# A change to a kernel

A Trainium2 kernel in raw Bass. Each change is traced through the code before it is run; then its result is given, and at the end why.

## The inputs

From the reference program:

~~~python
D_MODEL = 1024
BATCH = 1
SEQ = 1024
DEPTH = 2
DEC_BATCH = 1
DEC_SEQ = 64
PAST_LEN = 512
CHUNK = 64
QBLOCK = 128
N_BRANCH = 3
BRANCH_W = D_MODEL // 2
H_RET = 4
DV_RET = BRANCH_W // H_RET
DK_RET = DV_RET // 2
ROPE_BASE = 10000.0
H_FOX = 8
HD_FOX = BRANCH_W // H_FOX
H_GDN = 4
DK_GDN = BRANCH_W // H_GDN
DV_GDN = BRANCH_W // H_GDN
CONV_W = 4
CONV_CH = 2 * H_GDN * DK_GDN + H_GDN * DV_GDN
NORM_EPS = 1e-6
IN_SPLITS = (H_RET * DK_RET, H_RET * DK_RET, H_RET * DV_RET, BRANCH_W,
             H_FOX * HD_FOX, H_FOX * HD_FOX, H_FOX * HD_FOX, H_FOX, BRANCH_W,
             H_GDN * DK_GDN, H_GDN * DK_GDN, H_GDN * DV_GDN, H_GDN, H_GDN, BRANCH_W,
             N_BRANCH * D_MODEL)
IN_W = sum(IN_SPLITS)
kernel_name = 'hybrid_stream_encoder_step'
_drawn_inputs = setup_inputs
def setup_inputs(seed: int = 0) -> dict:
    key = jax.random.key(seed)
    ks = jax.random.split(key, 24)
    f32 = jnp.float32
    def nrm(k, shape, s):
        return jax.random.normal(k, shape, f32) * s
    dt = jnp.exp(jax.random.uniform(ks[15], (DEPTH, H_GDN), f32, np.log(1e-3), np.log(1e-1)))
    return {
        'x_prompt': nrm(ks[0], (BATCH, SEQ, D_MODEL), 1.0),
        'x_sample': nrm(ks[1], (DEC_BATCH, DEC_SEQ, D_MODEL), 1.0),
        'c_prompt': nrm(ks[2], (BATCH, D_MODEL), 1.0),
        'c_sample': nrm(ks[3], (DEC_BATCH, D_MODEL), 1.0),
        'cache_fox_k': nrm(ks[4], (DEPTH, DEC_BATCH, H_FOX, PAST_LEN, HD_FOX), 1.0),
        'cache_fox_v': nrm(ks[5], (DEPTH, DEC_BATCH, H_FOX, PAST_LEN, HD_FOX), 1.0),
        'cache_fox_logf': jax.nn.log_sigmoid(3.0 + nrm(ks[6], (DEPTH, DEC_BATCH, H_FOX, PAST_LEN), 1.0)),
        'state_ret': nrm(ks[7], (DEPTH, DEC_BATCH, H_RET, DK_RET, DV_RET), 1.0),
        'state_gdn': nrm(ks[8], (DEPTH, DEC_BATCH, H_GDN, DK_GDN, DV_GDN), 0.1),
        'state_gdn_conv': nrm(ks[9], (DEPTH, DEC_BATCH, CONV_W - 1, CONV_CH), 1.0),
        'norm_w': 1.0 + nrm(ks[10], (DEPTH, D_MODEL), 0.1),
        'ada_w': nrm(ks[11], (DEPTH, D_MODEL, 3 * D_MODEL), 0.5 * D_MODEL ** -0.5),
        'ada_b': nrm(ks[12], (DEPTH, 3 * D_MODEL), 0.02),
        'w_in': nrm(ks[13], (DEPTH, D_MODEL, IN_W), D_MODEL ** -0.5),
        'fox_f_bias': jax.random.uniform(ks[14], (DEPTH, H_FOX), f32, 1.0, 5.0),
        'gdn_a_log': jnp.log(jax.random.uniform(ks[16], (DEPTH, H_GDN), f32, 1.0, 16.0)),
        'gdn_dt_bias': dt + jnp.log(-jnp.expm1(-dt)),
        'gdn_conv_w': nrm(ks[17], (DEPTH, CONV_W, CONV_CH), CONV_W ** -0.5),
        'ret_norm_w': 1.0 + nrm(ks[18], (DEPTH, BRANCH_W), 0.1),
        'gdn_norm_w': 1.0 + nrm(ks[19], (DEPTH, DV_GDN), 0.1),
        'w_branch': nrm(ks[20], (DEPTH, N_BRANCH, BRANCH_W, D_MODEL), BRANCH_W ** -0.5),
        'w_out': nrm(ks[21], (DEPTH, D_MODEL, D_MODEL), D_MODEL ** -0.5),
        'final_norm_w': 1.0 + nrm(ks[22], (D_MODEL,), 0.1),
    }
def setup_inputs(seed=0):
    import zlib
    import numpy as np
    out = dict(_drawn_inputs(seed))
    spreads = {}
    factors = {'cache_fox_k': 5.094,
     'cache_fox_v': 3.835,
     'cache_fox_logf': 8.0,
     'ret_norm_w': 3.648,
     'gdn_norm_w': 3.593}
    for name, (base, spread) in spreads.items():
        noise = np.random.default_rng([zlib.crc32(name.encode()), seed]).standard_normal(out[name].shape)
        drawn = base * np.exp(spread * noise) if base else spread * noise
        out[name] = jnp.asarray(drawn.astype(out[name].dtype))
    for name, factor in factors.items():
        out[name] = (out[name] * factor).astype(out[name].dtype)
    return out
~~~

## The kernel

This version passes the check below. Parts that the changes do not touch are left out, as marked.

~~~python
from contextlib import ExitStack
import numpy as np
import concourse.bass as bass
from concourse import mybir
F32 = mybir.dt.float32
F32R = mybir.dt.float32r
ALU = mybir.AluOpType
ACT = mybir.ActivationFunctionType
AXX = mybir.AxisListType.X
P = 128
D = 1024
DEPTH = 2
SEQ = 1024
DEC = 64
PAST = 512
TOK = SEQ + DEC
NTILE = SEQ // P + 1
PADTOK = NTILE * P
SEGS = [(0, 364), (364, 364), (728, TOK - 728)]
STREAMS = [(0, 512), (512, 512), (SEQ, DEC)]
KC = D // P
EPS = 1e-6
N_BLOCKS = 77
FKEYS = SEQ + PAST + DEC
# ... lines 25 to 27 left out
PIECES = [(3, 0, SEQ), (UW - DEC, SEQ, DEC)]
RAW_SEGS = [[(3, 0, 364)], [(367, 0, 364)], [(731, 0, SEQ - 728), (UW - DEC, SEQ - 728, DEC)]]
LEVELS = [2, 4, 8, 16, 32, 64]
GAMMA = [1.0 - 2.0 ** (-5.0 - h) for h in range(4)]
# ... lines 32 to 38 stand in the diff
        same = (i[:, None] // (2 * s)) == (i[None, :] // (2 * s))
        lev.append((same & ((i[:, None] // s) % 2 == 0) & ((i[None, :] // s) % 2 == 1)).astype(float))
    causal = np.where(i[None, :] > i[:, None], 1e30, 0.0)
# ... lines 42 to 48 stand in the diff
    ang = (inv.astype(np.float32)[:, None] * pos[None, :]).astype(np.float32)
    cos = np.cos(ang.astype(np.float64))
    sin = np.sin(ang.astype(np.float64))
    rot = np.stack([np.tile(cos, (4, 1)), np.concatenate([-sin, sin, -sin, sin])], axis=1)
    ret = []
    for g in range(2):
        gam = GAMMA[2 * g:2 * g + 2]
        dist = np.abs(i[:, None] - i[None, :])
        seen = (i[:, None] // 64) <= (i[None, :] // 64)
        dt = np.concatenate([np.where(seen, 0.125 * x ** dist, 0.0) for x in gam], axis=1)
        per = np.repeat(gam, 64)
        dq = per[:, None] ** (i[None, :] + 1)
        kd = 0.125 * per[None, :] ** (P - 1 - i)[:, None]
        kds = 0.125 * per[None, :] ** np.maximum(DEC - 1 - i, 0)[:, None]
        dc = np.stack([per ** P, per ** DEC], axis=1)
        ret.append(np.concatenate([dt, dq, kd, kds, dc], axis=1))
    f = np.float32
    return masks.astype(f), rot.astype(f), np.stack(ret).astype(f)
RETC = 2 * P + P + 2 * P + 2
def build(nc, A, O):
    with ExitStack() as ctx:
        def sb(name, shape, dt=F32):
            return ctx.enter_context(nc.sbuf_tensor("sb_" + name, shape, dt))
        sems = []
        def sem(name):
            s = ctx.enter_context(nc.semaphore(name))
            sems.append(s)
            return s
# ... lines 77 to 79 left out
        raw_qk = sb("raw_qk", [P, 2, UW])
        masks = sb("masks", [P, 13, P])
        cT = sb("cT", [P, KC, 2])
        consts = sb("consts", [P, 4])
# ... lines 84 to 90 stand in the diff
        def scratch(name, shape):
            return nc.dram_tensor("scratch_" + name, shape, F32, kind="Internal").ap()
        dx = scratch("x", (KC, P, TOK))
        do = scratch("o", (12, P, TOK))
        dfk = scratch("fcum", (8, FKEYS))
        dg = scratch("g", (4, PADTOK))
        db = scratch("beta", (4, PADTOK))
        slot_loaded = [sem(f"slot_loaded_{i}") for i in range(6)]
# ... lines 99 to 101 left out
        params_loaded = sem("params_loaded")
# ... lines 103 to 108 left out
        proj_done = sem("proj_done")
        evacuated = sem("evacuated")
        bank_ready = sem("bank_ready")
        act_took = sem("act_took")
        dve_took = sem("dve_took")
        stored = sem("stored")
        act_step = sem("act_step")
        dve_step = sem("dve_step")
        squares = sem("squares")
        squares_used = sem("squares_used")
        roots = sem("roots")
# ... lines 120 to 124 left out
        tap_done = sem("tap_done")
        conv_done = sem("conv_done")
        silu_done = sem("silu_done")
        normed = sem("normed")
        decays = sem("decays")
        exps = sem("exps")
        level_mask = sem("level_mask")
        level_x = sem("level_x")
        state_ready = sem("state_ready")
        chain_pe = sem("chain_pe")
        rhs_ready = sem("rhs_ready")
        upd_ready = sem("upd_ready")
        out_pe = sem("out_pe")
# ... lines 138 to 143 stand in the diff
        scaled = sem("scaled")
        gate_pe = sem("gate_pe")
        cleared = sem("cleared")
        nums = [s.num for s in sems]
        clear = range(min(nums), max(nums) + 1)
        assert len(clear) == len(sems)
        def barrier():
            nc.multi_engine_barrier(list(nc.engines), sems_to_clear=clear)
        def ln_chain(eng, ins, count, s):
            count[0] += 1
            ins.then_inc(s, 1)
            eng.wait_ge(s, count[0])
        class Ring:
            def __init__(self, owners, first, banks):
                self.owners, self.first, self.banks = owners, first, banks
            def bank(self, n):
                return self.first + n % self.banks
            def acquire(self, pe, n):
                m = n - self.banks
                if m >= 0 and not isinstance(self.owners[m], str):
                    pe.wait_ge(*self.owners[m])
                elif m >= 0:
                    who = self.owners[m]
                    pe.wait_ge(act_took if who == "act" else dve_took,
                               sum(o == who for o in self.owners[:m + 1]))
# ... lines 169 to 172 left out
        def project(pe, e, first_bank, banks, slot, done=None, src=None, after=None):
            for s, (a, w) in enumerate(SEGS):
                if e + s >= banks:
                    pe.wait_ge(evacuated, e + s - banks + 1)
                for k in range(KC):
                    if after is not None and s == 0:
                        pe.wait_ge(after, k + 1)
                    mm = three(pe, ps[:, first_bank + (e + s) % banks, 0:w], ws[:, slot, 0, k, :],
# ... lines 181 to 190 left out
        def turns(gen, n):
            for _ in range(n):
                next(gen, None)
        def take(act, e, first_bank, banks, dst, func=ACT.Copy):
# ... lines 195 to 197 left out
        def take_into(act, e, s, first_bank, banks, buf):
            act.wait_ge(proj_done, e + 1)
            for u, c, w in RAW_SEGS[s]:
                ins = act.activation(buf[:, u:u + w], ps[:, first_bank + e % banks, c:c + w], ACT.Copy)
            ins.then_inc(evacuated, 1)
        def take_raw(act, e, e0, first_bank, banks):
            x, s = divmod(e - e0, 3)
            take_into(act, e, s, first_bank, banks, raw_qk[:, x, :])
        def split_block(pool, slot, to, n):
            pool.tensor_copy(ws[:, to, 0], wraw[:, slot]).then_inc(split_hi, 1)
            pool.wait_ge(split_hi, n)
            pool.tensor_tensor(ws[:, to, 1], wraw[:, slot], ws[:, to, 0].bitcast(F32), ALU.subtract)\
                .then_inc(split_ready, 1)
        def split_blocks(pool, last_entry):
            nb = len(last_entry)
            for b in range(2, nb + 2):
                pool.wait_ge(proj_done, last_entry[b - 2])
                if b >= nb:
                    pool.wait_ge(slot_loaded[b - nb], 16)
                split_block(pool, b % nb, b % 2, b - 1)
# ... lines 218 to 225 left out
        def sum_features(pe, ring, n, sq):
            for s, (a, w) in enumerate(SEGS):
                ring.acquire(pe, n + s)
                pe.matmul(ps[:, ring.bank(n + s), 0:w], ones, sq[:, a:a + w],
                          start=True, stop=True).then_inc(bank_ready, 1)
# ... lines 231 to 234 left out
        def Q4(ap):
            return ap.rearrange("p (t c) -> p t c", c=P)
        def tiles_of(mask):
            return mask.unsqueeze(1).to_broadcast([P, NTILE, P])
        G3 = [(0, 4), (4, 4), (8, 1)]
# ... lines 240 to 399 left out
                    def link(ins):
                        ln_chain(dve, ins, st, dve_step)
# ... lines 402 to 464 left out
        def root_pair(act, ring, n, r):
            for s, (a, w) in enumerate(SEGS):
                act.wait_ge(bank_ready, n + s + 1)
                act.activation(r[:, a:a + w], ps[:, ring.bank(n + s), 0:w], ACT.Sqrt, bias=eps_c,
                               scale=1.0 / P).then_inc(act_took, 1)
        def finish_head(dve, link, need, raw, r, w_col, z):
            dve.wait_ge(act_took, need)
            link(dve.reciprocal(r, r))
            link(dve.scalar_tensor_tensor(raw, raw, w_col, r, ALU.mult, ALU.mult))
            dve.tensor_tensor(z, z, raw, ALU.mult).then_inc(out_done, 1)
        def retention_group(L, g, ph):
            work = ph.enter_context(nc.sbuf_tensor("sb_ret", [P, 13 * PADTOK + 11 * P + RETC + 8 + 4096], F32))
            def slab(i):
                return work[:, i * PADTOK:(i + 1) * PADTOK]
# ... lines 479 to 611 left out
                    def taken(m):
                        if m < 6:
                            a, w = SEGS[m % 3]
                            take(act, 5 + m, B0, NB, zs[m // 3][:, a:a + w], ACT.Silu)
                        else:
                            take_raw(act, 5 + m, 11, B0, NB)
# ... lines 618 to 629 left out
                    def square(h):
                        act.wait_ge(act_took, 3 * (h + 1))
                        act.activation(sq, raw[h], ACT.Square).then_inc(squares, 1)
# ... lines 633 to 658 left out
                    def link(ins):
                        ln_chain(dve, ins, st, dve_step)
# ... lines 661 to 714 left out
        def fox_group(L, g, ph):
# ... lines 716 to 720 left out
            V = work[:, at:at + 13 * P].rearrange("p (t c) -> p t c", c=P)
# ... lines 722 to 728 left out
            PT = work[:, at:at + 2048].rearrange("p (b c) -> p b c", b=2)
# ... lines 730 to 757 left out
            with nc.Block() as block:
# ... lines 759 to 860 left out
                    def taken(m):
                        if m < 3:
                            a, w = SEGS[m]
                            take(act, 3 + m, B0, NB, zs[:, a:a + w], ACT.Silu)
                        else:
                            take_raw(act, 3 + m, 6, B0, NB)
# ... lines 867 to 877 left out
                def _(dve):
                    st = [0]
                    def link(ins):
                        ln_chain(dve, ins, st, dve_step)
                    def maxima(s):
# ... lines 883 to 890 left out
                        src = ps[0:rows, 2 * (s % 2):2 * (s % 2) + 2, :].rearrange("p b c -> p (b c)")
# ... lines 892 to 917 left out
                    for s, (t, h) in enumerate(steps):
# ... lines 919 to 924 left out
                        for c in range(0, len(blk), 4):
                            part = blk[c:c + 4]
                            n = entry[("p", s, c // 4)]
                            full = sum(1 for b in part if b[1] == P)
                            dve.wait_ge(bank_ready, n + 1)
                            src = ps[:, 4 + n % 2, 0:P * len(part)].rearrange("p (b c) -> p b c", c=P)
                            dst = PT[:, s % 2, P * c:P * (c + len(part))].rearrange("p (b c) -> p b c", c=P)
                            if full:
                                ins = dve.tensor_copy(dst[:, 0:full, 0:rows], src[:, 0:full, 0:rows])
                            else:
                                ins = dve.tensor_copy(dst[0:DEC, 0, 0:rows], src[0:DEC, 0, 0:rows])
                            ins.then_inc(dve_took, 1)
# ... lines 937 to 939 left out
                        link(dve.reciprocal(mx[0:rows, s, 4:5], mx[0:rows, s, 3:4]))
                        n = entry[("v", s)]
                        dve.wait_ge(bank_ready, n + 1)
                        dve.tensor_scalar(otok[0:rows, t % 2, 64 * h:64 * h + 64], ps[0:rows, 4 + n % 2, 0:64],
                                          mx[0:rows, s, 4:5], None, ALU.mult).then_inc(dve_took, 1)
                    keep(8)
                    dve.wait_ge(dve_took, entry[("o", 8)] + 1)
                    dve.wait_ge(evacuated, 6)
# ... lines 948 to 994 stand in the diff
                    for x in range(3):
                        sp.dma_start(ub[x][:, 3 + SEQ:6 + SEQ], row("hist", gi * 3 + x)).then_inc(hist_loaded, 16)
                    sp.dma_start(cw, row("cwT", gi)).then_inc(params_loaded, 16)
                    sp.dma_start(nw, row("gnwT", L)).then_inc(params_loaded, 16)
                    sp.dma_start(Grow, dg[bass.ds(g, 1), :].rearrange("a c -> (a c)").partition_broadcast(P))\
                        .then_inc(params_loaded, 16)
                    sp.dma_start(brow, db[bass.ds(g, 1), :].rearrange("a c -> (a c)").partition_broadcast(P))\
                        .then_inc(params_loaded, 16)
                    with nc.allow_non_contiguous_dma(reason="a small turn of gates"):
                        sp.dma_start(gcol, dg[bass.ds(g, 1), :].rearrange("a (t p) -> (a p) t", p=P))\
                            .then_inc(params_loaded, 16)
                        sp.dma_start(bcol, db[bass.ds(g, 1), :].rearrange("a (t p) -> (a p) t", p=P))\
                            .then_inc(params_loaded, 16)
                    sp.dma_start(S[:, 2, :], row("sgdn", gi)).then_inc(params_loaded, 16)
                    for x in range(3):
                        if x == 2:
                            sp.wait_ge(evacuated, 3)
                        sp.dma_start(row("p_conv", gi * 3 + x), ub[x][:, SEQ:SEQ + 3]).then_inc(stored, 16)
                        sp.dma_start(row("s_conv", gi * 3 + x), ub[x][:, UW - 3:UW]).then_inc(stored, 16)
                    reload_weights(sp, L * N_BLOCKS + 31 + g * 4 + 4, 4)
# ... lines 1015 to 1027 stand in the diff
                        pass
                    fill = blocks(pe, [(3, 1), (6, 2), (9, 3)], B0, NB)
                    def turn(first, src):
                        for n, (t, c) in enumerate(G3):
                            ring.acquire(pe, first + n)
                            for j in range(c):
# ... lines 1034 to 1091 stand in the diff
                        pe.matmul(ps[:, 2, 0:P], Q4(Kd)[:, t, :], Ui, start=True, stop=True)\
# ... lines 1093 to 1103 stand in the diff
                        for u, a, w in ((0, 0, SEQ), (3 + SEQ, SEQ, DEC)):
# ... lines 1105 to 1175 stand in the diff
                    def link(ins):
                        ln_chain(dve, ins, st, dve_step)
                    dve.memset(ub[2][:, 0:3], 0.0).then_inc(cleared, 1)
                    dve.memset(S[:, 1, :], 0.0).then_inc(cleared, 1)
                    dve.memset(qT[:, TOK:PADTOK], 0.0).then_inc(cleared, 1)
                    dve.memset(kT[:, TOK:PADTOK], 0.0).then_inc(cleared, 1)
                    dve.memset(vT[:, TOK:PADTOK], 0.0).then_inc(cleared, 1)
# ... lines 1183 to 1191 stand in the diff
                                                               cw[:, 4 * x + j:4 * x + j + 1], c[:, b:b + w],
# ... lines 1193 to 1265 stand in the diff
                                                 ALU.mult, ALU.add).then_inc(rhs_ready, 1)
                        dve.wait_ge(chain_pe, 3 * i + 2)
                        if i >= 4:
                            dve.wait_ge(out_pe, i - 3)
                        dve.tensor_copy(Ui, ps[:, 1, 0:P]).then_inc(upd_ready, 1)
                        src = S[:, 2 if t == 8 else t % 2, :]
                        dst = S[:, 2 if t == 8 else (t + 1) % 2, :]
                        dve.wait_ge(chain_pe, 3 * i + 3)
                        if t == 8:
# ... lines 1275 to 1284 stand in the diff
            work = ph.enter_context(nc.sbuf_tensor("sb_merged", [P, KC * TOK + TOK], F32))
            mg = work[:, 0:KC * TOK].rearrange("p (k t) -> p k t", k=KC)
            os = ph.enter_context(nc.sbuf_tensor("sb_o_split", [P, 2, 4, TOK], F32R))
            wbs = ph.enter_context(nc.sbuf_tensor("sb_wb_split", [P, 2, 2, 4, P], F32R))
            extra = work[:, KC * TOK:KC * TOK + TOK]
            def gate(u, s):
                if u < 2:
                    return [(raw_qk[:, u, b:b + w], c, w) for b, c, w in RAW_SEGS[s]]
                a, w = SEGS[s]
# ... lines 1294 to 1299 left out
            first = L * N_BLOCKS + 47
            with nc.Block() as block:
                @block.sync
                def _(sp):
                    def load_o(n):
                        for k in range(4):
                            sp.dma_start(os[:, 1, k, :].bitcast(F32), do[4 * n + k]).then_inc(o_loaded, 16)
                    def load_wb(u):
                        sp.dma_start(wb_raw(u), row("wbr", L * NU + u)).then_inc(branch_loaded[u % 4], 16)
                    def load_block(b):
                        sp.dma_start(wraw[:, b % 4], row("wblk", first + b)).then_inc(slot_loaded[b % 4], 16)
# ... lines 1311 to 1501 left out
    for first in (fox, gdn):
# ... lines 1503 to 1528 left out
    masks, rot, retc = shape_constants()
# ... lines 1530 to 1564 left out
    def conv(v):
        return v.reshape(DEPTH, 4, 3, P, 3).transpose(0, 4, 2, 1, 3).reshape(DEPTH, 1, 3, 1536)
# ... lines 1567 to 1573 left out
    return tuple(np.ascontiguousarray(v) for v in out)
~~~

## The check

Each version is built for the chip and then run in the instruction-level simulator with its race detector on. The run must end, and the outputs must be finite and agree with the reference within bounds. A version can fail by a data race, a semaphore race, a deadlock, NaN or inf, wrong values, a read of memory that it has not written, or a refusal by the build. The simulator fills memory that was never written with NaN and refuses most reads of bytes that still belong to an earlier tile.

## Change 1, to the kernel above

~~~diff
--- before.py
+++ after.py
@@ -32,7 +32,7 @@
 def shape_constants():
     i = np.arange(P)
     ident = np.eye(P)
-    incl = (i[:, None] <= i[None, :]).astype(float)
+    future = np.where(i[:, None] > i[None, :], 1e30, 0.0)
     strict = (i[:, None] < i[None, :]).astype(float)
     lev = []
     for s in [1] + LEVELS:
@@ -42,7 +42,7 @@
     swap = np.zeros((P, P))
     for r in range(P):
         swap[(r // 64) * 64 + (r + 32) % 64, r] = 1.0
-    masks = np.stack([ident, np.ones((P, P)), incl, strict, causal, swap] + lev, axis=1)
+    masks = np.stack([ident, np.ones((P, P)), future, strict, causal, swap] + lev, axis=1)
     half = 32
     inv = np.float32(10000.0) ** (-np.arange(half, dtype=np.float32) / np.float32(half))
     pos = np.concatenate([np.arange(SEQ), PAST + np.arange(DEC)]).astype(np.float32)
@@ -84,7 +84,7 @@
         nwT = sb("nwT", [P, KC])
         adab = sb("adab", [P, 24])
         modT = sb("modT", [P, 24, 2])
-        ident, ones, incl, strict = (masks[:, m, :] for m in range(4))
+        ident, ones, future, strict = (masks[:, m, :] for m in range(4))
         causal, swap = masks[:, 4, :], masks[:, 5, :]
         eps_c, l2_c, one_c = consts[:, 0:1], consts[:, 1:2], consts[:, 2:3]
         ps = ctx.enter_context(nc.psum_tensor("ps", [P, 8, 512], F32))
@@ -138,6 +138,8 @@
         out_took = sem("out_took")
         out_done = sem("out_done")
         scores_pe = sem("scores_pe")
+        beta_decay = sem("beta_decay")
+        norm_sums = sem("norm_sums")
         logits = sem("logits")
         probs = sem("probs")
         merged = sem("merged")
@@ -948,47 +950,45 @@
                     dve.tensor_tensor(zs, zs, oo, ALU.mult).then_inc(out_took, 1)
             barrier()
         def delta_group(L, g, ph):
-            work = ph.enter_context(nc.sbuf_tensor("sb_delta", [P, 13 * PADTOK + 1000], F32))
+            work = ph.enter_context(nc.sbuf_tensor("sb_delta", [P, 16 * PADTOK + 1000], F32))
             def slab(i):
                 return work[:, i * PADTOK:(i + 1) * PADTOK]
             ub = [raw_qk[:, 0, :], raw_qk[:, 1, :], work[:, 0:UW]]
             cv = [slab(2), slab(3), slab(4)]
             qT, kT, vT = cv
-            AT = vT
             Grow, brow, E, LT, XT, Kd, Vb = (slab(i) for i in (5, 6, 7, 8, 9, 10, 11))
-            X, T, LM = slab(6), slab(0), slab(1)
+            X, T, LM = brow, slab(0), [slab(1), slab(14)]
+            AT = slab(13)
             sq = [slab(8), slab(9)]
-            rt = [slab(10), slab(11)]
+            rt = [slab(13), slab(14)]
             raw, sqo, ro = slab(8), slab(0), slab(1)
             zs = slab(12)[:, 0:TOK]
-            at = 13 * PADTOK
+            at = 16 * PADTOK
             gcol, bcol, nbg, kdc = (work[:, at + 9 * i:at + 9 * i + 9] for i in range(4))
             at += 36
-            egl = work[:, at:at + 9]
-            at += 9
             cw, nw = work[:, at:at + 12], work[:, at + 12:at + 13]
             at += 13
-            S = work[:, 13 * 0 + at:at + 3 * P].rearrange("p (b c) -> p b c", b=3)
-            R, U = LM[:, 0:4 * P], LM[:, 4 * P:8 * P]
+            S = work[:, at:at + 3 * P].rearrange("p (b c) -> p b c", b=3)
+            R, U = slab(15)[:, 0:4 * P], slab(15)[:, 4 * P:8 * P]
             gi = L * 4 + g
-            owners = ["act"] * 6 + ["dve"] * 12
+            owners = ["act"] * 6 + ["dve"] * 6 + ["act"] * 6
             lev_first = []
-            for i in range(len(LEVELS)):
+            for s in LEVELS:
                 lev_first.append(len(owners))
-                owners += ["act"] * 3 + ["dve"] * (6 if i < len(LEVELS) - 1 else 3)
+                owners += ["act"] * 3 + ["dve"] * (6 if s == 32 else 3)
             norm_first = len(owners)
-            owners += ["act"] * 3
             ring = Ring(owners, 0, 5)
-            B0, NB = 5, 3
+            B0, NB, SUM_BANK = 5, 2, 7
+            CHAIN = [8] + list(range(8))
+            PARTS = [(0, 384), (384, 384), (768, TOK - 768)]
             def taken(who, n):
                 return sum(o == who for o in owners[:n + 1])
             def turned(n):
                 return min(n // 8, 6)
-            def level_out(eng, i, n):
-                if i < 0:
-                    eng.wait_ge(level_x, 1)
-                else:
-                    eng.wait_ge(dve_took, taken("dve", lev_first[i] + 3 + 2 * n + 1))
+            def level_entry(i, n):
+                return lev_first[i] + 3 + (2 * n if LEVELS[i] == 32 else n)
+            step_turns = [5] * 6 + [4] * 3
+            turns_before = [6 + sum(step_turns[:i]) for i in range(10)]
             with nc.Block() as block:
                 @block.sync
                 def _(sp):
@@ -1015,13 +1015,44 @@
                     sp.wait_ge(state_ready, 9)
                     sp.dma_start(row("p_gdn", gi), S[:, 0, :]).then_inc(stored, 16)
                     sp.dma_start(row("s_gdn", gi), S[:, 2, :]).then_inc(stored, 16)
-                    sp.wait_ge(out_done, 1)
-                    sp.dma_start(do[bass.ds(8 + g, 1)].rearrange("a p t -> (a p) t"), zs).then_inc(stored, 16)
-                    sp.wait_ge(stored, 144)
+                    out = do[bass.ds(8 + g, 1)].rearrange("a p t -> (a p) t")
+                    sp.wait_ge(out_done, 2)
+                    sp.dma_start(out[:, 0:768], zs[:, 0:768]).then_inc(stored, 16)
+                    sp.wait_ge(out_done, 3)
+                    sp.dma_start(out[:, 768:TOK], zs[:, 768:TOK]).then_inc(stored, 16)
+                    sp.wait_ge(stored, 160)
                     all_loaded(sp, 4)
                 @block.gpsimd
                 def _(pool):
-                    split_blocks(pool, [3, 6, 9, 12])
+                    pool.wait_ge(params_loaded, 112)
+                    pool.tensor_tensor(Q4(E), Q4(Grow), gcol.unsqueeze(2).to_broadcast([P, NTILE, P]),
+                                       ALU.subtract).then_inc(beta_decay, 1)
+                    pool.tensor_tensor(kdc.unsqueeze(2), Q4(Grow)[:, :, P - 1:P], gcol.unsqueeze(2),
+                                       ALU.subtract)
+                    pool.wait_ge(beta_decay, 1)
+                    pool.tensor_tensor(Q4(E), Q4(E), tiles_of(future), ALU.subtract).then_inc(decays, 1)
+                    pool.tensor_tensor(Q4(brow), Q4(brow), tiles_of(strict), ALU.mult).then_inc(beta_decay, 1)
+                    pool.wait_ge(proj_done, 3)
+                    split_block(pool, 2, 0, 1)
+                    pool.wait_ge(exps, 1)
+                    pool.wait_ge(beta_decay, 2)
+                    pool.tensor_tensor(brow, brow, E, ALU.mult).then_inc(beta_decay, 1)
+                    pool.wait_ge(proj_done, 6)
+                    split_block(pool, 3, 1, 2)
+                    pool.wait_ge(dve_took, 3)
+                    for i in range(len(LEVELS)):
+                        if i >= 2:
+                            pool.wait_ge(bank_ready, lev_first[i - 2] + 3)
+                        pool.tensor_tensor(Q4(LM[i % 2]), Q4(LT), tiles_of(masks[:, 7 + i, :]), ALU.mult)\
+                            .then_inc(level_mask, 1)
+                        if i == 1:
+                            pool.wait_ge(bank_ready, 12)
+                            pool.wait_ge(exps, 3)
+                            pool.tensor_tensor(qT, qT, Grow, ALU.mult).then_inc(decays, 1)
+                    for i in range(2):
+                        pool.wait_ge(slot_loaded[i], 16)
+                        pool.wait_ge(proj_done, 9 + 3 * i)
+                        split_block(pool, i, i, 3 + i)
                 @block.tensor
                 def _(pe):
                     for _ in project(pe, 0, B0, NB, 0):
@@ -1034,58 +1065,73 @@
                                 mm = pe.transpose(ps[:, ring.bank(first + n), P * j:P * j + P],
                                                   Q4(src)[:, t + j, :], ident)
                             mm.then_inc(bank_ready, 1)
-                    def products(first, lhs, rhs, group):
-                        n, (t, c) = group, G3[group]
-                        ring.acquire(pe, first + n)
+                    def products(e, lhs, rhs, n):
+                        t, c = G3[n]
+                        ring.acquire(pe, e)
                         for j in range(c):
-                            mm = pe.matmul(ps[:, ring.bank(first + n), P * j:P * j + P],
+                            mm = pe.matmul(ps[:, ring.bank(e), P * j:P * j + P],
                                            Q4(lhs)[:, t + j, :], Q4(rhs)[:, t + j, :], start=True, stop=True)
                         mm.then_inc(bank_ready, 1)
-                    for x in range(2):
-                        turns(fill, 8)
-                        pe.wait_ge(squares, x + 1)
-                        sum_features(pe, ring, 3 * x, sq[x])
-                    turns(fill, 8)
+                    def part_sums(p):
+                        a, w = PARTS[p]
+                        pe.wait_ge(squares, 3 + p)
+                        if p:
+                            pe.wait_ge(roots, p)
+                        pe.matmul(ps[:, SUM_BANK, 0:w], ones, sqo[:, a:a + w], start=True, stop=True)\
+                            .then_inc(norm_sums, 1)
+                    turns(fill, 4)
+                    pe.wait_ge(squares, 1)
+                    sum_features(pe, ring, 0, sq[1])
+                    turns(fill, 6)
+                    pe.wait_ge(squares, 2)
+                    sum_features(pe, ring, 3, sq[0])
+                    turns(fill, 6)
+                    pe.wait_ge(normed, 1)
+                    for n in range(3):
+                        products(6 + n, kT, kT, n)
+                    turns(fill, 4)
+                    pe.wait_ge(normed, 2)
+                    for n in range(3):
+                        products(9 + n, kT, qT, n)
+                    turns(fill, 4)
+                    turn(12, kT)
                     pe.wait_ge(silu_done, 3)
-                    turn(6, vT)
-                    pe.wait_ge(normed, 2)
-                    turn(9, kT)
-                    for n in range(3):
-                        products(12, kT, kT, n)
-                    for n in range(3):
-                        products(15, kT, qT, n)
+                    turn(15, vT)
                     for i in range(len(LEVELS)):
-                        f = lev_first[i]
                         pe.wait_ge(level_mask, i + 1)
                         for n in range(3):
-                            level_out(pe, i - 1, n)
-                            products(f, LM, X, n)
-                        turns(fill, 2)
+                            if i and LEVELS[i - 1] == 32:
+                                pe.wait_ge(dve_took, taken("dve", level_entry(i - 1, n) + 1))
+                            else:
+                                pe.wait_ge(level_x, 3 * i + n + 1)
+                            products(lev_first[i] + n, LM[i % 2], X, n)
+                        turns(fill, 1)
                         for n in range(3):
-                            pe.wait_ge(act_took, taken("act", f + n))
-                            products(f + 3 + (n if i < len(LEVELS) - 1 else 0), T, XT, n)
-                            if i < len(LEVELS) - 1:
-                                products(f + 4 + n, XT, T, n)
-                        turns(fill, 1)
+                            pe.wait_ge(act_took, taken("act", lev_first[i] + n))
+                            products(level_entry(i, n), T, XT, n)
+                            if LEVELS[i] == 32:
+                                products(level_entry(i, n) + 1, XT, T, n)
                     pe.wait_ge(act_took, taken("act", norm_first - 1))
                     pe.wait_ge(dve_took, taken("dve", norm_first - 1))
-                    pe.wait_ge(decays, 3)
-                    for i, t in enumerate([8] + list(range(8))):
+                    pe.wait_ge(decays, 2)
+                    for i, t in enumerate(CHAIN):
                         src = S[:, 2 if t == 8 else t % 2, :]
                         if i:
                             pe.wait_ge(state_ready, i)
                         else:
                             pe.wait_ge(params_loaded, 112)
-                        pe.wait_ge(cleared, 6)
+                            pe.wait_ge(cleared, 6)
                         pe.matmul(ps[:, 0, 0:P], Q4(kT)[:, t, :], src, start=True, stop=True)\
                             .then_inc(chain_pe, 1)
-                        turns(fill, 1)
+                        turns(fill, 2)
                         pe.wait_ge(rhs_ready, i + 1)
                         pe.matmul(ps[:, 1, 0:P], Q4(XT)[:, t, :], R[:, P * (i % 4):P * (i % 4) + P],
                                   start=True, stop=True).then_inc(chain_pe, 1)
                         if i >= 2:
                             pe.wait_ge(out_took, i - 1)
                         pe.matmul(ps[:, 3 + i % 2, 0:P], src, Q4(qT)[:, t, :], start=True, stop=False)
+                        if i in (5, 8):
+                            part_sums(i // 7)
                         turns(fill, 1)
                         pe.wait_ge(upd_ready, i + 1)
                         Ui = U[:, P * (i % 4):P * (i % 4) + P]
@@ -1093,11 +1139,8 @@
                             .then_inc(chain_pe, 1)
                         pe.matmul(ps[:, 3 + i % 2, 0:P], Ui, Q4(AT)[:, t, :], start=False, stop=True)\
                             .then_inc(out_pe, 1)
-                        turns(fill, 1)
-                    turns(fill, 72)
-                    pe.wait_ge(squares, 3)
-                    pe.wait_ge(state_ready, 9)
-                    sum_features(pe, ring, norm_first, sqo)
+                        turns(fill, step_turns[i] - 3)
+                    part_sums(2)
                 @block.scalar
                 def _(act):
                     def tap(x):
@@ -1105,71 +1148,87 @@
                             ins = act.activation(cv[x][:, a:a + w], ub[x][:, u:u + w], ACT.Copy,
                                                  scale=cw[:, 4 * x:4 * x + 1])
                         ins.then_inc(tap_done, 1)
-                    def silu(x):
-                        act.wait_ge(conv_done, x + 1)
+                    def silu(x, n):
+                        act.wait_ge(conv_done, n)
                         act.activation(cv[x][:, 0:TOK], cv[x][:, 0:TOK], ACT.Silu).then_inc(silu_done, 1)
-                    def square(x):
-                        act.wait_ge(silu_done, x + 1)
+                    def square(x, n):
+                        act.wait_ge(silu_done, n)
                         act.activation(sq[x][:, 0:TOK], cv[x][:, 0:TOK], ACT.Square).then_inc(squares, 1)
                     def z(s):
                         a, w = SEGS[s]
                         take(act, 3 + s, B0, NB, zs[:, a:a + w], ACT.Silu)
+                    def roots_of(x, first):
+                        for s, (a, w) in enumerate(SEGS):
+                            act.wait_ge(bank_ready, first + s + 1)
+                            act.activation(rt[x][:, a:a + w], ps[:, ring.bank(first + s), 0:w], ACT.Sqrt,
+                                           bias=l2_c if x == 0 else eps_c,
+                                           scale=float(P) if x == 0 else 1.0).then_inc(act_took, 1)
+                    def tiles_out(dst, first, col):
+                        for n, (t, c) in enumerate(G3):
+                            act.wait_ge(bank_ready, first + n + 1)
+                            for j in range(c):
+                                ins = act.activation(Q4(dst)[:, t + j, :],
+                                                     ps[:, ring.bank(first + n), P * j:P * j + P],
+                                                     ACT.Copy, scale=col[:, t + j:t + j + 1])
+                            ins.then_inc(act_took, 1)
+                    def part_square(p):
+                        a, w = PARTS[p]
+                        act.wait_ge(out_took, (4, 7, 9)[p])
+                        act.activation(sqo[:, a:a + w], raw[:, a:a + w], ACT.Square).then_inc(squares, 1)
+                    def part_root(p):
+                        a, w = PARTS[p]
+                        act.wait_ge(norm_sums, p + 1)
+                        act.activation(ro[:, a:a + w], ps[:, SUM_BANK, 0:w], ACT.Sqrt, bias=eps_c,
+                                       scale=1.0 / P).then_inc(roots, 1)
                     act.wait_ge(hist_loaded, 48)
                     act.wait_ge(params_loaded, 112)
+                    tap(1)
                     tap(0)
-                    tap(1)
-                    for s in range(3):
+                    for s in range(2):
                         take_into(act, s, s, B0, NB, ub[2])
+                    silu(1, 1)
+                    square(1, 1)
+                    take_into(act, 2, 2, B0, NB, ub[2])
                     act.wait_ge(evacuated, 3)
                     act.wait_ge(cleared, 6)
                     tap(2)
-                    silu(0)
-                    square(0)
-                    z(0)
-                    silu(1)
-                    square(1)
-                    z(1)
-                    def roots_of(x):
-                        for s, (a, w) in enumerate(SEGS):
-                            n = 3 * x + s
-                            act.wait_ge(bank_ready, n + 1)
-                            act.activation(rt[x][:, a:a + w], ps[:, ring.bank(n), 0:w], ACT.Sqrt,
-                                           bias=l2_c if x == 0 else eps_c,
-                                           scale=float(P) if x == 0 else 1.0).then_inc(act_took, 1)
-                    roots_of(0)
-                    roots_of(1)
-                    z(2)
-                    silu(2)
+                    silu(0, 2)
+                    square(0, 2)
+                    roots_of(1, 0)
+                    roots_of(0, 3)
                     act.wait_ge(decays, 1)
                     act.activation(E, E, ACT.Exp).then_inc(exps, 1)
                     act.activation(kdc, kdc, ACT.Exp).then_inc(exps, 1)
                     act.activation(Grow, Grow, ACT.Exp).then_inc(exps, 1)
                     act.activation(gcol, gcol, ACT.Exp).then_inc(exps, 1)
+                    z(0)
+                    z(1)
+                    silu(2, 3)
+                    z(2)
+                    act.wait_ge(exps, 2)
+                    tiles_out(Kd, 12, kdc)
+                    tiles_out(Vb, 15, bcol)
+                    act.wait_ge(stored, 96)
                     for i in range(len(LEVELS)):
-                        if i == 0:
-                            act.wait_ge(conv_done, 3)
-                            act.wait_ge(stored, 96)
                         for n, (t, c) in enumerate(G3):
                             e = lev_first[i] + n
                             act.wait_ge(bank_ready, e + 1)
                             act.activation(Q4(T)[:, t:t + c, :], Q4(ps[:, ring.bank(e), 0:P * c]), ACT.Copy)\
                                 .then_inc(act_took, 1)
+                    for i, t in enumerate(CHAIN):
+                        act.wait_ge(out_pe, i + 1)
+                        act.activation(Q4(raw)[:, t, :], ps[:, 3 + i % 2, 0:P], ACT.Copy).then_inc(out_took, 1)
+                        if i in (3, 6):
+                            part_square(i // 5)
+                        if i == 5:
+                            part_root(0)
+                        if i == 8:
+                            part_square(2)
+                            part_root(1)
+                            part_root(2)
                         for m in range(6):
-                            if turned(3 * (i - 1) + 2) <= m < turned(3 * i + 2):
+                            if (turned(turns_before[i]) if i else 0) <= m < turned(turns_before[i + 1]):
                                 take_raw(act, 6 + m, 6, B0, NB)
-                    for i, t in enumerate([8] + list(range(8))):
-                        act.wait_ge(out_pe, i + 1)
-                        if i == 0:
-                            act.wait_ge(level_mask, len(LEVELS))
-                        act.activation(Q4(raw)[:, t, :], ps[:, 3 + i % 2, 0:P], ACT.Copy).then_inc(out_took, 1)
-                        for m in range(6):
-                            if turned(18 + 3 * i if i else 17) <= m < turned(18 + 3 * (i + 1)):
-                                take_raw(act, 6 + m, 6, B0, NB)
-                    for m in range(turned(45), 6):
-                        take_raw(act, 6 + m, 6, B0, NB)
-                    act.wait_ge(out_took, 9)
-                    act.activation(sqo, raw, ACT.Square).then_inc(squares, 1)
-                    root_pair(act, ring, norm_first, ro)
                 @block.vector
                 def _(dve):
                     st = [0]
@@ -1183,9 +1242,9 @@
                     dve.memset(S[:, 0, :], 0.0).then_inc(cleared, 1)
                     dve.wait_ge(cleared, 6)
                     dve.wait_ge(params_loaded, 112)
-                    def conv(x):
+                    def conv(x, n):
                         u, c = ub[x], cv[x]
-                        dve.wait_ge(tap_done, x + 1)
+                        dve.wait_ge(tap_done, n)
                         for j in range(1, 4):
                             for a, b, w in ((0, 0, SEQ), (3 + SEQ, SEQ, DEC)):
                                 ins = dve.scalar_tensor_tensor(c[:, b:b + w], u[:, a + j:a + j + w],
@@ -1193,73 +1252,61 @@
                                                                ALU.mult, ALU.add)
                             if j == 3:
                                 ins.then_inc(conv_done, 1)
-                                dve.wait_ge(conv_done, x + 1)
                             else:
                                 link(ins)
-                    conv(0)
-                    conv(1)
-                    link(dve.tensor_tensor(Q4(E), Q4(Grow), gcol.unsqueeze(2).to_broadcast([P, NTILE, P]),
-                                           ALU.subtract))
-                    link(dve.tensor_tensor(kdc.unsqueeze(2), Q4(Grow)[:, :, P - 1:P], gcol.unsqueeze(2),
-                                           ALU.subtract))
-                    dve.tensor_scalar(E, E, 0.0, None, ALU.min).then_inc(decays, 1)
-                    conv(2)
-                    for x in range(2):
-                        dve.wait_ge(act_took, 3 * (x + 1))
+                    conv(1, 1)
+                    conv(0, 2)
+                    conv(2, 3)
+                    for n, x in enumerate((1, 0)):
+                        dve.wait_ge(act_took, 3 * (n + 1))
                         r = rt[x][:, 0:TOK]
                         link(dve.reciprocal(r, r))
                         dve.tensor_tensor(cv[x][:, 0:TOK], cv[x][:, 0:TOK], r, ALU.mult).then_inc(normed, 1)
-                        dve.wait_ge(normed, x + 1)
+                    dve.wait_ge(beta_decay, 3)
                     for n, (t, c) in enumerate(G3):
+                        a, w = P * t, P * c
                         dve.wait_ge(bank_ready, 7 + n)
-                        dve.tensor_tensor(Q4(Vb)[:, t:t + c, :], Q4(ps[:, ring.bank(6 + n), 0:P * c]),
-                                          bcol[:, t:t + c].unsqueeze(2).to_broadcast([P, c, P]), ALU.mult)\
-                            .then_inc(dve_took, 1)
-                    dve.wait_ge(exps, 4)
-                    link(dve.tensor_tensor(Q4(E), Q4(E), incl.unsqueeze(1).to_broadcast([P, NTILE, P]), ALU.mult))
-                    link(dve.tensor_copy(egl.unsqueeze(2), Q4(Grow)[:, :, P - 1:P]))
-                    link(dve.scalar_tensor_tensor(nbg, bcol, -1.0, gcol, ALU.mult, ALU.mult))
+                        dve.tensor_tensor(LT[:, a:a + w], ps[:, ring.bank(6 + n), 0:w], brow[:, a:a + w],
+                                          ALU.mult).then_inc(dve_took, 1)
+                        dve.wait_ge(dve_took, n + 1)
+                        link(dve.tensor_tensor(Q4(XT)[:, t:t + c, :], Q4(LT)[:, t:t + c, :],
+                                               masks[:, 6, :].unsqueeze(1).to_broadcast([P, c, P]), ALU.mult))
+                        link(dve.tensor_tensor(Q4(XT)[:, t:t + c, :],
+                                               ident.unsqueeze(1).to_broadcast([P, c, P]),
+                                               Q4(XT)[:, t:t + c, :], ALU.subtract))
+                        dve.transpose(X[:, a:a + w], XT[:, a:a + w]).then_inc(level_x, 1)
                     for n, (t, c) in enumerate(G3):
                         dve.wait_ge(bank_ready, 10 + n)
-                        dve.tensor_tensor(Q4(Kd)[:, t:t + c, :], Q4(ps[:, ring.bank(9 + n), 0:P * c]),
-                                          kdc[:, t:t + c].unsqueeze(2).to_broadcast([P, c, P]), ALU.mult)\
-                            .then_inc(dve_took, 1)
-                    link(dve.tensor_tensor(Q4(brow), Q4(brow), strict.unsqueeze(1).to_broadcast([P, NTILE, P]),
-                                           ALU.mult))
-                    for x, dst in enumerate((LT, AT)):
+                        dve.tensor_tensor(Q4(AT)[:, t:t + c, :], Q4(ps[:, ring.bank(9 + n), 0:P * c]),
+                                          Q4(E)[:, t:t + c, :], ALU.mult).then_inc(dve_took, 1)
+                    dve.wait_ge(exps, 4)
+                    link(dve.scalar_tensor_tensor(nbg, bcol, -1.0, gcol, ALU.mult, ALU.mult))
+                    for i, half in enumerate(LEVELS):
                         for n, (t, c) in enumerate(G3):
-                            e = 12 + 3 * x + n
+                            e, a, w = level_entry(i, n), P * t, P * c
                             dve.wait_ge(bank_ready, e + 1)
-                            dve.tensor_tensor(Q4(dst)[:, t:t + c, :], Q4(ps[:, ring.bank(e), 0:P * c]),
-                                              Q4(E)[:, t:t + c, :], ALU.mult).then_inc(dve_took, 1)
-                    dve.wait_ge(dve_took, taken("dve", 17))
-                    link(dve.tensor_tensor(LT, LT, brow, ALU.mult))
-                    link(dve.tensor_tensor(Q4(XT), Q4(LT), masks[:, 6, :].unsqueeze(1).to_broadcast([P, NTILE, P]),
-                                           ALU.mult))
-                    link(dve.tensor_tensor(Q4(XT), ident.unsqueeze(1).to_broadcast([P, NTILE, P]), Q4(XT),
-                                           ALU.subtract))
-                    dve.transpose(X, XT).then_inc(level_x, 1)
-                    dve.tensor_tensor(qT, qT, Grow, ALU.mult).then_inc(decays, 2)
-                    for i in range(len(LEVELS)):
-                        f = lev_first[i]
-                        if i:
-                            dve.wait_ge(bank_ready, lev_first[i - 1] + 3)
-                        dve.tensor_tensor(Q4(LM), Q4(LT),
-                                          masks[:, 7 + i, :].unsqueeze(1).to_broadcast([P, NTILE, P]),
-                                          ALU.mult).then_inc(level_mask, 1)
-                        last = i == len(LEVELS) - 1
-                        for n, (t, c) in enumerate(G3):
-                            e = f + 3 + (n if last else 2 * n)
-                            dve.wait_ge(bank_ready, e + (1 if last else 2))
-                            ins = dve.tensor_tensor(Q4(XT)[:, t:t + c, :], Q4(XT)[:, t:t + c, :],
-                                                    Q4(ps[:, ring.bank(e), 0:P * c]), ALU.subtract)
-                            ins.then_inc(dve_took, 1)
-                            if not last:
-                                ins = dve.tensor_tensor(Q4(X)[:, t:t + c, :], Q4(X)[:, t:t + c, :],
-                                                        Q4(ps[:, ring.bank(e + 1), 0:P * c]), ALU.subtract)
-                                ins.then_inc(dve_took, 1)
-                        dve.wait_ge(dve_took, taken("dve", f + (5 if last else 8)))
-                    for i, t in enumerate([8] + list(range(8))):
+                            dve.tensor_tensor(XT[:, a:a + w], XT[:, a:a + w], ps[:, ring.bank(e), 0:w],
+                                              ALU.subtract).then_inc(dve_took, 1)
+                            dve.wait_ge(dve_took, taken("dve", e))
+                            if half < 32:
+                                dve.transpose(X[:, a:a + w], XT[:, a:a + w]).then_inc(level_x, 1)
+                            elif half == 32:
+                                dve.wait_ge(bank_ready, e + 2)
+                                dve.wait_ge(level_x, 3 * i + n + 1)
+                                dve.tensor_tensor(X[:, a:a + w], X[:, a:a + w], ps[:, ring.bank(e + 1), 0:w],
+                                                  ALU.subtract).then_inc(dve_took, 1)
+                    dve.wait_ge(dve_took, taken("dve", norm_first - 1))
+                    def finish(p, step):
+                        a, w = PARTS[p]
+                        r, o, gate = ro[:, a:a + w], raw[:, a:a + w], zs[:, a:a + w]
+                        if step == 0:
+                            dve.wait_ge(roots, p + 1)
+                            link(dve.reciprocal(r, r))
+                        elif step == 1:
+                            link(dve.scalar_tensor_tensor(o, o, nw, r, ALU.mult, ALU.mult))
+                        else:
+                            dve.tensor_tensor(gate, gate, o, ALU.mult).then_inc(out_done, 1)
+                    for i, t in enumerate(CHAIN):
                         Ri, Ui = (b[:, P * (i % 4):P * (i % 4) + P] for b in (R, U))
                         dve.wait_ge(chain_pe, 3 * i + 1)
                         dve.scalar_tensor_tensor(Ri, ps[:, 0, 0:P], nbg[:, t:t + 1], Q4(Vb)[:, t, :],
@@ -1275,10 +1322,15 @@
                             dve.wait_ge(out_pe, 1)
                         elif i >= 2:
                             dve.wait_ge(out_pe, i)
-                        dve.scalar_tensor_tensor(dst, src, egl[:, t:t + 1], ps[:, 2, 0:P], ALU.mult, ALU.add)\
-                            .then_inc(state_ready, 1)
+                        dve.scalar_tensor_tensor(dst, src, Q4(Grow)[:, t, P - 1:P], ps[:, 2, 0:P],
+                                                 ALU.mult, ALU.add).then_inc(state_ready, 1)
                         dve.wait_ge(state_ready, i + 1)
-                    finish_head(dve, link, taken("act", norm_first + 2), raw[:, 0:TOK], ro[:, 0:TOK], nw, zs)
+                        if i in (6, 7):
+                            finish(0, i - 6)
+                    finish(0, 2)
+                    for p in (1, 2):
+                        for step in range(3):
+                            finish(p, step)
             barrier()
         def merge(L, ph):
             NU = 24
~~~

### Trace

1. Hunks in order.
 - Mask 2 changes from `incl` to `future` (1e30 below the diagonal); the stack order is unchanged.
 - Semaphores `beta_decay` and `norm_sums` are added.
 - `work` grows from 13 to 16 slabs. `AT` and `rt[0]` share slab 13; `LM` becomes slabs 1 and 14, with `rt[1]` in 14; `X` aliases `brow`; `R` and `U` sit in slab 15; `egl` goes.
 - Ring owners are rebuilt. Fill banks become 5 and 6, and bank 7 is `SUM_BANK`.
 - The `zs` store is split in two, `stored` to 160.
 - Pool takes over the decay maths, the level masks and `qT *= Grow`.
 - PE: products come earlier, and levels below 32 drop the second product.
 - ACT: taps are reordered, `Kd` and `Vb` are evacuated here, and norms run in parts.
 - DVE: `X` comes from transposes below 32, has a PSUM update at 32, and the head finish is interleaved.

2. Space. `sb_delta` is 16*1152 + 1000 = 19432 floats per partition. `sb_ret` in the same kernel is 13*1152 + 1408 + 642 + 8 + 4096 = 21130 floats, and both are entered on a phase stack passed in as `ph`. The delta phase stays below a phase that fits.

3. Decay mask. Does dropping `min(E, 0)` allow an overflow? For i <= j the exponent is a difference of cumulative log gates. In the padding of tile 8 the old code already used `Grow[:, :, P-1:P]` unclipped for `kdc` and `egl`, so column 127 holds the final sum. For i > j, subtracting 1e30 makes Exp return 0. How the columns between are padded is in lines left out, and nothing printed shows them differing.

4. Pool chain. `E` raises `beta_decay` to 1, the `kdc` subtraction follows, the wait for 1 precedes the second `E` write, and that write raises `decays` to 1. ACT waits `decays` 1 before its in-place Exp on `E`, `kdc`, `Grow` and `gcol`. The `kdc` write carries no increment of its own; the Trainium skill's PSUM page calls the GpSimd queue strict FIFO, and each Q7 core handles its own 16 partitions in order. `brow*strict` makes 2, `brow*E` waits `exps` 1 and 2 and makes 3, and DVE waits 3. All operands are in SBUF, as Pool requires.

5. Norm entries. `square(1,1)` feeds entries 0..2 and `square(0,2)` entries 3..5. `roots_of(1, 0)` gives `act_took` 3 and `roots_of(0, 3)` gives 6. DVE enumerates `(1, 0)` and waits 3, then 6. PE takes `kT` at `normed` 1 and `qT` at 2. The counts agree.

6. Deadlock before the levels? Fill turns run 4, 10, 16, 20, 24. Entry 5 (turn 17) needs `evacuated` 4, which is `z(0)`; that needs `proj_done` 4, eight turns, already issued. `z(1)` needs turn 16, issued before the `normed` 1 wait. Ring entry 11 needs `dve_took` 1, which needs `beta_decay` 3; Pool reaches it before its `proj_done` 6 wait. Entry 17 needs `act_took` 7 from `tiles_out(Kd, ...)`, after `z(2)`, whose 24 turns are issued. No cycle appears.

7. Slab reuse. `LT` and `XT` overlay `sq[0]` and `sq[1]`; DVE writes them after `bank_ready` 7, past the sums. `LM[1]` overlays `rt[1]`; Pool waits `dve_took` 3, after the normalising multiply. `T` overlays `ub[2]`; ACT has passed `conv_done` 3 in `silu(2, 3)` and waits `stored` 96. `X` overwrites `brow` one group at a time, after `dve_took` n+1 confirms that group's read. These orders hold.

8. Level numbering. `lev_first` = 18, 24, 30, 36, 42, 51 and `norm_first` = 57. For i = 0, `level_entry` is 21, 22, 23; for i = 4 (32) it is 45, 47, 49; for i = 5 it is 54, 55, 56. `level_x` is 3 after the seed and gains 3 in each of four levels, reaching 15. PE waits 3i+n+1: 1..3 at i = 0 and 13..15 at i = 4. At i = 5 it waits `dve_took` for entries 46, 48, 50. The counts match.

9. Levels below 32, trip i = 0, n = 0: PE computes entry 21 from `T` and `XT`. DVE waits `bank_ready` 22, subtracts into `XT`, waits for its own `dve_took`, then transposes into `X`. PE has no later read of that `XT` part in this level, and all three `LM`-by-`X` products precede entry 21 in PE order. The skill's VectorE page says the transpose works in 32x32 blocks; with half at most 16 the matrix is block diagonal in blocks of 32, so the transpose is exact.

10. Level 32, i = 4, n = 0. PE issues `products(level_entry(i, n), T, XT, n)` as entry 45, then `products(level_entry(i, n) + 1, XT, T, n)` as entry 46. The second reads `Q4(XT)[:, 0:4]` as its stationary operand. DVE has e = 45, a = 0, w = 512. It runs `dve.wait_ge(bank_ready, e + 1)`, that is 46, which entry 45's last matmul satisfies. It then issues `dve.tensor_tensor(XT[:, a:a + w], XT[:, a:a + w], ps...` with `XT` as the destination. The line `dve.wait_ge(bank_ready, e + 2)` comes only after that write. Does anything else hold DVE until entry 46 has read `XT`?

11. Candidates. The ring acquire for entry 46 waits on m = 41, which DVE satisfied in level 16, so it orders PE after older work only. `level_x` and `act_took` do not involve entry 46. The preceding waits on DVE are for its own earlier subtractions. The PE side has no wait on entry 45's evacuation before entry 46, so DVE's write is not ordered after PE's read or before it. The removed code had `dve.wait_ge(bank_ready, e + (1 if last else 2))` ahead of the same write, which covered exactly this read. For n = 1 (entries 47, 48) and n = 2 (49, 50; w = 128) the pattern repeats.

12. Nature of the conflict. PE entry 46 comprises four transposed-operand loads and matmuls directly behind entry 45, while DVE starts a 512-column write as soon as 45 is counted. PE and DVE are independent engines over SBUF, so only a semaphore could order them. The values could be spoiled too, since the `X` update needs the old `XT`.

13. Remaining places. Chain step turns total 42, with 6 in the levels and 24 before them, making 72; whether the final `proj_done` increment precedes the generator's last yield is in lines left out. `part_sums` uses bank 7 alone, guarded by `roots`. `out_done` 2 and 3 follow the parts in order, and `stored` 160 is ten stores.

14. Weighing. The unordered write of `XT` against entry 46 exists on every schedule and is reached at level 32, before the chain. Everything examined ahead of it is ordered. The forecast is a reported data race on `XT`.

Verdict before the run: it fails with a data race (chance of passing: 4 in 100).

### Result

The version failed with a data race.

~~~text
RaceCondition: Single-core race (core 0)
WRITE(sb_delta) without proper synchronization with prior op READ(sb_delta) which is PE instruction #3901, but this WRITE is only synchronized with PE instructions through #3900.
Prior Instruction I-3752 :  PE Matmult wait:S[dve_took]>=18 out=[dt.float32@ps_set+512:[[4096, 128], [1, 128]]] in=[dt.float32@sb_delta_set:[[19432, 128], [1, 128]], dt.float32@sb_delta_set+10368:[[19432, 128], [1, 128]]] start_tensor_calc=True stop_tensor_calc=True tile_size=(128, 128) tile_position=(0, 0) 
Current Instruction I-4315 : DVE TensorTensor wait:S[bank_ready]>=46 out=[dt.float32@sb_delta_set+10368:[[19432, 128], [1, 512]]] in=[dt.float32@sb_delta_set+10368:[[19432, 128], [1, 512]], dt.float32@ps_set:[[4096, 128], [1, 512]]] op=AluOpType.subtract  update:S[dve_took]++1
~~~

## Trying a fix

Steps 10 and 11 found it: I-4315 is the `XT` subtraction (10368 = 9*1152, slab 9) at `bank_ready` 46; I-3752 is entry 46 (bank 1, `dve_took` 18). At level 32 the wait must be `e + 2` before the write; other levels have no second reader.

~~~diff
--- before.py
+++ after.py
@@ -1285,5 +1285,5 @@
                         for n, (t, c) in enumerate(G3):
                             e, a, w = level_entry(i, n), P * t, P * c
-                            dve.wait_ge(bank_ready, e + 1)
+                            dve.wait_ge(bank_ready, e + (2 if half == 32 else 1))
                             dve.tensor_tensor(XT[:, a:a + w], XT[:, a:a + w], ps[:, ring.bank(e), 0:w],
                                               ALU.subtract).then_inc(dve_took, 1)
@@ -1292,5 +1292,4 @@
                                 dve.transpose(X[:, a:a + w], XT[:, a:a + w]).then_inc(level_x, 1)
                             elif half == 32:
-                                dve.wait_ge(bank_ready, e + 2)
                                 dve.wait_ge(level_x, 3 * i + n + 1)
                                 dve.tensor_tensor(X[:, a:a + w], X[:, a:a + w], ps[:, ring.bank(e + 1), 0:w],
~~~

DVE now writes `XT` only after entries 46, 48 and 50 have read their group. No cycle arises: entry 46 reuses the bank of 41, 48 that of 43, and 50 that of 45, whose evacuation needs only 46. The moved wait still covers the `X` update. The main risk lies behind the stop, in the chain, the split norm and the last `proj_done`, whose generator is left out; the printed counts there agree. Chance of passing: 85 in 100.

The patched version passed the check.

The patched version passed in the simulator and was not run on a chip. The patch cures the fault: at level 32 the `XT` subtraction now follows the second product's read. The message reports entry 46 alone; for entries 48 and 50 the same race follows from the same lines. The level loop shows no other place to mend. The pass bears out the chain, split norm and last `proj_done` together; none was tested alone.

## Why change 1 failed

PE and DVE run independently, so only a semaphore can order them: the rule is in the Trainium skill's architecture page. Before the change, the wait for the second product stood ahead of the `XT` write on all levels but the last, which had one product. A chip is exposed too, because entry 46 can read a partly updated `XT`; whether a chip then gives wrong values was not run.

The trace in hindsight. The forecast was right, with the right pair. Steps 10 and 11 decided it, and both hold.

Step 3 leaves the padded gate columns to lines left out, and step 13 does the same for the last `proj_done` increment. The failing run stops before settling those doubts. The patched version's pass settles them for the simulator only.

The runs showed no second fault.

To carry over. When a change alters the waits around an in-place update, or which trips of a loop issue a further reader of the buffer, check on each trip that the update is ordered, by its own wait or through others, after every other engine's read of the old contents, not only after the product whose bank the update consumes.
